# A change to a kernel

A Trainium2 kernel in Tile. Each change is traced through the code before it is run; then its result is given, and at the end why.

## The reference

~~~python
import jax, jax.numpy as jnp
from jax import lax
import numpy as np
D_MODEL = 1024
BATCH = 1
SEQ = 1024
DEPTH = 2
CHUNK = 64
N_A_LAYERS = DEPTH // 2
N_B_LAYERS = DEPTH - N_A_LAYERS
GMLP_BLOCK = 128
GMLP_WIDTH = D_MODEL
GMLP_GROUPS = 8
GMLP_GROUP_DIM = GMLP_WIDTH // GMLP_GROUPS
N_HEADS = 16
HEAD_DIM = D_MODEL // N_HEADS
LEFT_CHUNKS = 8
BAND = (LEFT_CHUNKS + 1) * CHUNK
PAD = LEFT_CHUNKS * CHUNK
REL_CLIP = 128
REL_SIZE = 2 * REL_CLIP + 1
D_FF = ((8 * D_MODEL // 3 + 127) // 128) * 128
CONV_WIDTH = 3
EPS = 1e-6
NEG_INF = -1e30
kernel_name = "hybrid_gmlp_chunkattn_yoco_convffn"
def rmsnorm(x, g):
    xf = x.astype(jnp.float32)
    y = xf * lax.rsqrt(jnp.mean(xf * xf, axis=-1, keepdims=True) + EPS)
    return (y * g.astype(jnp.float32)).astype(x.dtype)
def gmlp_mixer(h, w_in, v_norm_g, w_s, b_s, w_out):
    B, S, _ = h.shape
    z = jax.nn.gelu(h @ w_in)
    u, v = jnp.split(z, 2, axis=-1)
    v = rmsnorm(v, v_norm_g)
    pos_chunk = jnp.arange(GMLP_BLOCK) // CHUNK
    mask = pos_chunk[:, None] >= pos_chunk[None, :]
    w = jnp.where(mask[None], w_s, 0)
    v = v.reshape(B, S // GMLP_BLOCK, GMLP_BLOCK, GMLP_GROUPS, GMLP_GROUP_DIM)
    s = jnp.einsum('gij,bnjgc->bnigc', w, v) + b_s.T[None, None, :, :, None]
    out = u * s.reshape(B, S, GMLP_WIDTH)
    return out @ w_out
def chunk_attention(h, k, v, w_q, rel_bias, w_o):
    B, S, _ = h.shape
    nc = S // CHUNK
    scale = HEAD_DIM ** -0.5
    q = (h @ w_q).reshape(B, nc, CHUNK, N_HEADS, HEAD_DIM) * scale
    qc = jnp.moveaxis(q, 1, 0)
    kp = jnp.pad(k, ((0, 0), (PAD, 0), (0, 0), (0, 0)))
    vp = jnp.pad(v, ((0, 0), (PAD, 0), (0, 0), (0, 0)))
    qi = jnp.arange(CHUNK)[:, None]
    kj = jnp.arange(BAND)[None, :]
    rel_idx = jnp.clip(qi - kj + PAD, -REL_CLIP, REL_CLIP) + REL_CLIP
    bias = rel_bias[:, rel_idx].astype(jnp.float32)
    def one_chunk(args):
        c, qb = args
        start = c * CHUNK
        kb = lax.dynamic_slice_in_dim(kp, start, BAND, axis=1)
        vb = lax.dynamic_slice_in_dim(vp, start, BAND, axis=1)
        sc = jnp.einsum('bqhd,bkhd->bhqk', qb, kb).astype(jnp.float32) + bias
        valid = (start - PAD + jnp.arange(BAND)) >= 0
        sc = jnp.where(valid[None, None, None, :], sc, NEG_INF)
        p = jax.nn.softmax(sc, axis=-1).astype(vb.dtype)
        return jnp.einsum('bhqk,bkhd->bqhd', p, vb)
    o = lax.map(one_chunk, (jnp.arange(nc), qc))
    o = jnp.moveaxis(o, 0, 1).reshape(B, S, N_HEADS * HEAD_DIM)
    return o @ w_o
def conv_ffn(h, w_in, conv_w, conv_b, w_down):
    a = h @ w_in
    C = a.shape[-1]
    a = lax.conv_general_dilated(
        a, conv_w[:, None, :].astype(a.dtype), window_strides=(1,),
        padding=[(CONV_WIDTH - 1, 0)], dimension_numbers=('NWC', 'WIO', 'NWC'),
        feature_group_count=C) + conv_b
    up, gate = jnp.split(a, 2, axis=-1)
    return (jax.nn.silu(gate) * up) @ w_down
def setup_inputs(seed: int = 0) -> dict:
    key = jax.random.key(seed)
    ks = jax.random.split(key, 20)
    nrm = lambda k, shape, s: jax.random.normal(k, shape, jnp.float32) * s
    gain = lambda k, shape: 1.0 + nrm(k, shape, 0.02)
    HD = N_HEADS * HEAD_DIM
    return {
        "x": nrm(ks[0], (BATCH, SEQ, D_MODEL), 1.0),
        "a_norm_g": gain(ks[1], (N_A_LAYERS, D_MODEL)),
        "a_w_in": nrm(ks[2], (N_A_LAYERS, D_MODEL, 2 * GMLP_WIDTH), D_MODEL ** -0.5),
        "a_v_norm_g": gain(ks[3], (N_A_LAYERS, GMLP_WIDTH)),
        "a_w_s": nrm(ks[4], (N_A_LAYERS, GMLP_GROUPS, GMLP_BLOCK, GMLP_BLOCK), GMLP_BLOCK ** -0.5),
        "a_b_s": 1.0 + nrm(ks[5], (N_A_LAYERS, GMLP_GROUPS, GMLP_BLOCK), 0.01),
        "a_w_out": nrm(ks[6], (N_A_LAYERS, GMLP_WIDTH, D_MODEL), GMLP_WIDTH ** -0.5),
        "kv_norm_g": gain(ks[7], (D_MODEL,)),
        "w_kv": nrm(ks[8], (D_MODEL, 2 * HD), D_MODEL ** -0.5),
        "b_norm_g": gain(ks[9], (N_B_LAYERS, D_MODEL)),
        "b_w_q": nrm(ks[10], (N_B_LAYERS, D_MODEL, HD), D_MODEL ** -0.5),
        "b_rel_bias": nrm(ks[11], (N_B_LAYERS, N_HEADS, REL_SIZE), 0.5),
        "b_w_o": nrm(ks[12], (N_B_LAYERS, HD, D_MODEL), HD ** -0.5),
        "f_norm_g": gain(ks[13], (DEPTH, D_MODEL)),
        "f_w_in": nrm(ks[14], (DEPTH, D_MODEL, 2 * D_FF), D_MODEL ** -0.5),
        "f_conv_w": nrm(ks[15], (DEPTH, CONV_WIDTH, 2 * D_FF), CONV_WIDTH ** -0.5),
        "f_conv_b": nrm(ks[16], (DEPTH, 2 * D_FF), 0.01),
        "f_w_down": nrm(ks[17], (DEPTH, D_FF, D_MODEL), D_FF ** -0.5),
        "final_norm_g": gain(ks[18], (D_MODEL,)),
    }
def reference(x, a_norm_g, a_w_in, a_v_norm_g, a_w_s, a_b_s, a_w_out,
              kv_norm_g, w_kv, b_norm_g, b_w_q, b_rel_bias, b_w_o,
              f_norm_g, f_w_in, f_conv_w, f_conv_b, f_w_down, final_norm_g):
    B, S, _ = x.shape
    h = x
    k_shared = v_shared = None
    for l in range(DEPTH):
        if l < N_A_LAYERS:
            h = h + gmlp_mixer(rmsnorm(h, a_norm_g[l]), a_w_in[l], a_v_norm_g[l],
                               a_w_s[l], a_b_s[l], a_w_out[l])
        else:
            if l == N_A_LAYERS:
                kv = rmsnorm(h, kv_norm_g) @ w_kv
                k_shared, v_shared = jnp.split(kv, 2, axis=-1)
                k_shared = k_shared.reshape(B, S, N_HEADS, HEAD_DIM)
                v_shared = v_shared.reshape(B, S, N_HEADS, HEAD_DIM)
            j = l - N_A_LAYERS
            h = h + chunk_attention(rmsnorm(h, b_norm_g[j]), k_shared, v_shared,
                                    b_w_q[j], b_rel_bias[j], b_w_o[j])
        h = h + conv_ffn(rmsnorm(h, f_norm_g[l]), f_w_in[l], f_conv_w[l],
                         f_conv_b[l], f_w_down[l])
    return rmsnorm(h, final_norm_g)
_drawn_inputs = setup_inputs
def setup_inputs(seed=0):
    import zlib
    import numpy as np
    out = dict(_drawn_inputs(seed))
    spreads = {}
    factors = {'a_norm_g': 2.825,
     'a_v_norm_g': 6.2,
     'a_b_s': 8.0,
     'kv_norm_g': 8.0,
     'b_norm_g': 8.0,
     'f_norm_g': 3.267,
     'f_conv_b': 6.822,
     'final_norm_g': 8.412,
     'b_rel_bias': 3.492}
    for name, (base, spread) in spreads.items():
        noise = np.random.default_rng([zlib.crc32(name.encode()), seed]).standard_normal(out[name].shape)
        drawn = base * np.exp(spread * noise) if base else spread * noise
        out[name] = __import__('jax').numpy.asarray(drawn.astype(out[name].dtype))
    for name, factor in factors.items():
        out[name] = (out[name] * factor).astype(out[name].dtype)
    return out
~~~

## The kernel

This version passes the check below. Parts that the changes do not touch are left out, as marked.

~~~python
from contextlib import ExitStack
from itertools import cycle
import numpy as np
import concourse.bass as bass
import concourse.tile as tile
from concourse import mybir
from concourse._compat import with_exitstack
F32 = mybir.dt.float32
F32R = mybir.dt.float32r
AF = mybir.ActivationFunctionType
ALU = mybir.AluOpType
AX = mybir.AxisListType
PSUM = bass.MemoryType.PSUM
DRAM = bass.MemoryType.DRAM
P = 128
T = 1024
D = 1024
H = 512
KD = D // P
NB = T // P
FF = 2816
NF = FF // P
NP = NF // 2
NH = 16
START = 58
LAG = 2
EPS = 1e-6
NEG = -1e30
C_AG, C_VG, C_KVG, C_BG, C_FG = 0, 8, 16, 24, 32
C_CW = 48
C_CB = C_CW + 2 * 3 * 2 * NF
C_B256 = C_CB + 2 * 2 * NF
C_N = C_B256 + NH
def f32(ap):
    return ap.bitcast(F32)
@with_exitstack
def trunk(ctx: ExitStack, tc: tile.TileContext, x, a_win, a_wv, a_wst, a_bs, a_wout, w_kv, w_q, w_o,
          f_win, f_wdown, bias, cst, consts, fgain, out):
    nc = tc.nc
    V, S, G = nc.vector, nc.scalar, nc.gpsimd
# ... lines 41 to 43 left out
    def tick(n=H):
        clock[0] += max(n / 2400, 0.107) + 0.0025
        if inside[0]:
            return
        inside[0] = True
        while pending and pending[0][0] <= clock[0]:
            pending.pop(0)[2]()
        inside[0] = False
    def put_off(us, fn):
        pending.append((clock[0] + us, len(pending), fn))
        pending.sort(key=lambda e: e[0])
    def catch_up():
        while pending:
            pending.pop(0)[2]()
    cp = ctx.enter_context(tc.tile_pool(name="cp", bufs=1))
    yp = ctx.enter_context(tc.tile_pool(name="yp", bufs=16))
    wp = ctx.enter_context(tc.tile_pool(name="wp", bufs=4))
    dp = ctx.enter_context(tc.tile_pool(name="dp", bufs=1, space=DRAM))
    psum = {}
    def open_psum(n, bufs, small=4):
        psum["ctx"], psum["n"] = ExitStack(), n
        psum["a"] = psum["ctx"].enter_context(tc.tile_pool(name="pj", bufs=bufs, space=PSUM, reuse_waits="tile"))
        open_small(small)
    def open_small(bufs=4):
        psum["s"] = psum["ctx"].enter_context(tc.tile_pool(name="sm", bufs=bufs, space=PSUM, reuse_waits="tile"))
    raws = {}
    def open_raw(bufs):
        raws["ctx"] = ExitStack()
        raws["p"] = raws["ctx"].enter_context(tc.tile_pool(name="wr", bufs=bufs, reuse_waits="tile"))
    def new_raw(shape, name="raw"):
        return raws["p"].tile(shape, F32, tag="raw", name=name)
    def open_places():
        psum["ctx"], psum["turn"] = ExitStack(), ExitStack()
        psum["up"], psum["gate"] = [None] * 2, [None] * 2
        for i, ctx, side in ((0, "ctx", "right"), (1, "turn", "left")):
            pool = psum[ctx].enter_context(tc.tile_pool(name=f"pl{i}", bufs=1, space=PSUM, side=side, reuse_waits="tile"))
            for n in ("up", "gate"):
                psum[n][i] = pool.tile([P, T], F32, tag=n, name=n)
        psum["banks"] = cycle([psum["gate"][1][:, hs] for hs in halves])
    def close_psum():
        psum["ctx"].close()
    def psA(name):
        return psum["a"].tile([P, psum["n"]], F32, tag="ps", name=name)
    def psS(name):
        if "banks" in psum:
            return next(psum["banks"])
        return psum["s"].tile([P, H], F32, tag="ps", name=name)
    cc = cp.tile([P, C_N], F32, name="cc")
    ident = cp.tile([P, P], F32, name="ident")
    ones = cp.tile([P, P], F32, name="ones")
    mhalf = cp.tile([P, NB], F32, name="mhalf")
# ... lines 95 to 98 left out
    def col(c):
        return cc[:, c:c + 1]
    def split(hi, lo, src, eng=V):
        behind[S] = S.copy(hi, src)
        return eng.tensor_tensor(lo, src, f32(hi), op=ALU.subtract)
    class Halves:
        def __init__(self, tiles):
            self.tiles = [t.rearrange("p (k c) -> p k c", c=P) for t in tiles]
        def __getitem__(self, i):
            return self.tiles[i[1] // 4][i[0], i[1] % 4, i[2]]
    def new_w():
        return wp.tile([P, H], F32R, tag="whi", name="whi"), wp.tile([P, H], F32R, tag="wlo", name="wlo")
    def load_w(src, gain=None, pool=None, new=None, lo=None):
# ... lines 112 to 116 left out
        if pool:
            w = tuple(pool.tile([P, T], F32R, tag=n, name=n).rearrange("p (k c) -> p k c", c=P) for n in ("whi", "wlo"))
# ... lines 119 to 124 left out
    def proj(ps, w, xs):
        for _ in products(ps, w, xs, range(KD), KD - 1):
            pass
# ... lines 128 to 143 left out
    halves = [slice(0, H), slice(H, T)]
    def rstd_of(sums, n, pool):
        v = pool.tile([P, NB], F32, tag="st", name="st")
        r = pool.tile([P, NB], F32, tag="st", name="st")
        behind["mean"] = V.tensor_scalar(v[:, :n], sums, 1.0 / D, EPS, op0=ALU.mult, op1=ALU.add)
        behind[G] = G.tensor_tensor(r[:, :n], v[:, :n], mhalf[:, :n], op=ALU.pow)
        return r
    def spread(r, pool):
        dg = pool.tile([P, 4, P], F32, tag="f", name="dg")
        V.tensor_tensor(dg, ident.unsqueeze(1).broadcast_to([P, 4, P]),
                        r[:, 0:4].unsqueeze(2).broadcast_to([P, 4, P]), op=ALU.mult)
        bc = psS("bc")
        nc.tensor.matmul(bc, ones, dg.rearrange("p a b -> p (a b)"), start=True, stop=True)
        return bc
    accs = [2]
    def square_sum(acc, h, m, pool, cs=slice(0, H), apart=False):
        if m < 2:
            acc.append(pool.tile([P, H], F32, tag="acc", name="acc", bufs=accs[0]))
            S.activation(acc[m], h, AF.Square)
            return
        sq = pool.tile([P, H], F32, tag="f", name="sq")
# ... lines 165 to 173 left out
    def rstd_rows(acc, pool, then, cs=slice(0, H)):
        pt = psS("pm")
        sums = [acc[0][:, cs], *([acc[1][:, cs]] if len(acc) > 2 and cs.start else []), *acc[2:]]
        n = (cs.stop - cs.start) // P
        for k, a in enumerate(sums):
            for i in range(n):
                nc.tensor.matmul(pt[:, i:i + 1], a[:, i * P:(i + 1) * P], ones[:, 0:1], start=k == i == 0,
                                 stop=k == len(sums) - 1, skip_group_check=True)
                tick(0)
        then(rstd_of(pt[:, :n], n, pool))
    def new_y():
        return yp.tile([P, H], F32R, tag="yh", name="yh"), yp.tile([P, H], F32R, tag="yl", name="yl")
    def norm_tile(h, bc, k, gain, pool):
        y = pool.tile([P, H], F32, tag="f", name="y")
        if gain is None:
            V.tensor_tensor(y, h, bc, op=ALU.mult)
        else:
            V.scalar_tensor_tensor(y, h, col(gain + k), bc, op0=ALU.mult, op1=ALU.mult)
        yh, yl = new_y()
        lo = split(yh, yl, y, V if k % 2 else G)
        if k == KD - 1:
            behind[V] = lo
        return yh, yl
    class Row:
        def __init__(self, parts):
            self.parts = parts
        def __getitem__(self, i):
            t = i[1].start // H
            return self.parts[t][i[0], i[1].start - t * H:i[1].stop - t * H]
    def new_h(pool):
        q = {jt: pool.tile([P, 4, H], F32, name="h%d%d" % jt) for jt in ((0, 1), (1, 0), (1, 1), (0, 0))}
        return q, [Row([q[k // 4, t][:, k % 4, :] for t in range(2)]) for k in range(KD)]
    def norm(h, acc, t, gain, ys):
        def scale(r):
            bc = spread(r, npl)
            def tile_k(k):
                ys[t][k] = norm_tile(h[k][:, halves[t]], bc, k, gain, npl)
            for k in range(KD):
                put_off(0.9 * k, lambda k=k: tile_k(k))
        put_off(8.5, lambda: rstd_rows(acc, npl, lambda r: put_off(2.9 if t else 6.0, lambda: scale(r))))
    LEFT = {1: "A11", 2: "A12", 3: "S4", 4: "A22", 5: "S1", 6: "S2", 7: "S3"}
    RIGHT = {1: "B11", 2: "B21", 3: "B22", 4: "T4", 5: "T1", 6: "T2", 7: "T3"}
    tpool, late = {}, []
    def new_x():
        return {n: [None] * 4 for n in ("B12", *RIGHT.values())}
    def new_t():
        return tuple(tpool["p"].tile([P, H], F32R, tag=n, name=n) for n in ("th", "tl"))
    def norm_first(h, acc, gain, X):
        def scale(r):
            bc = spread(r, npl)
            def tile_k(k):
                y = h[k][:, halves[0]]
                V.scalar_tensor_tensor(y, y, col(gain + k), bc, op0=ALU.mult, op1=ALU.mult)
                X["B21" if k >= 4 else "B11"][k % 4] = b = new_y()
                split(*b, y, V if k % 2 else G)
            for k in range(KD):
                put_off(0.9 * k, lambda k=k: tile_k(k))
        put_off(4.0, lambda: rstd_rows(acc, npl, lambda r: put_off(6.0, lambda: scale(r))))
# ... lines 232 to 234 left out
            def ys_of(k):
                return [[h[i][:, hs] for hs in halves] for i in (k, k + 4)]
            def part(n, k, new, y, eng=V):
                X[n][k] = b = new()
                split(*b, y, eng)
            def row(work, parts):
                for k, fn in enumerate(work):
                    fn(k)
                    if k:
                        parts(k - 1)
                parts(len(work) - 1)
            def scaled(k):
                y = h[k][:, halves[1]]
                V.scalar_tensor_tensor(y, y, col(gain + k), bc, op0=ALU.mult, op1=ALU.mult)
            def t1(k):
                (y11, y12), _ = ys_of(k)
                V.tensor_tensor(y11, y12, y11, op=ALU.subtract)
            def t2(k):
                (y11, y12), (y21, y22) = ys_of(k)
                V.tensor_tensor(y12, y22, y12, op=ALU.subtract)
                V.tensor_tensor(y22, y22, y11, op=ALU.subtract)
                G.tensor_tensor(y21, y21, y22, op=ALU.subtract)
# ... lines 257 to 264 left out
    def product(ps, w, xs, first):
        wh, wl = (a.rearrange("p (k c) -> p k c", c=P) for a in w)
        for k in range(4):
            while xs[k] is None:
                pending.pop(0)[2]()
            nc.tensor.matmul(ps, wh[:, k, :], xs[k][0], start=first and k == 0, stop=False, skip_group_check=True)
            tick()
            nc.tensor.matmul(ps, wl[:, k, :], xs[k][0], start=False, stop=False, skip_group_check=True)
            tick()
        for k in range(4):
            nc.tensor.matmul(ps, wh[:, k, :], xs[k][1], start=False, stop=k == 3, skip_group_check=True)
            tick()
    def block_sum(A, n, new, eng):
        if n not in A:
            a, b, op = {"S1": ("A21", "A22", ALU.add), "S2": ("S1", "A11", ALU.subtract),
                        "S3": ("A11", "A21", ALU.subtract), "S4": ("A12", "S2", ALU.subtract)}[n]
            a, b = block_sum(A, a, new, eng), block_sum(A, b, new, eng)
            A[n] = new()
            eng.tensor_tensor(A[n], a, b, op=op)
        return A[n]
    h_ctx = ExitStack()
    hp = h_ctx.enter_context(tc.tile_pool(name="hp", bufs=1, side="right", reuse_waits="tile"))
    npool_ctx = ExitStack()
    npl = npool_ctx.enter_context(tc.tile_pool(name="npl", bufs=3, side="right", reuse_waits="tile"))
    h_all, h = new_h(hp)
    hsave = [dp.tile([KD, P, T], F32, name=f"hsave{i}") for i in range(3)]
    open_psum(H, 4)
    open_raw(3)
    X = new_x()
    with tc.tile_pool(name="a1", bufs=1, reuse_waits="tile") as a1, \
            tc.tile_pool(name="a2", bufs=2, reuse_waits="tile") as a2, \
            tc.tile_pool(name="a8", bufs=8, reuse_waits="tile") as a8:
        ws = a1.tile([P, KD, 2 * P], F32R, name="ws")
        bsb = a1.tile([P, KD, P], F32, name="bsb")
        def load_x(t):
            st = a2.tile([P, 4], F32, tag="xst", name="xst")
            st2 = a2.tile([P, 4, 2], F32, tag="xst2", name="xst2")
            xs = [[a8.tile([P, H], F32, tag="x", name="xt") for j in range(2)] for i in range(4)]
            def load(i, j):
                return nc.sync.dma_start(xs[i][j], x[t * H + i * P:t * H + (i + 1) * P, halves[j]])
            def transpose(k, ps):
                for i in range(4):
                    nc.tensor.transpose(ps[:, i * P:(i + 1) * P], xs[i][k // 4][:, (k % 4) * P:(k % 4 + 1) * P], ident)
                    tick(0)
                (V.tensor_copy if k % 2 else S.copy)(h[k][:, halves[t]], ps)
            def transpose_block(i, j, ps, copy):
                for k in range(4):
                    nc.tensor.transpose(ps[:, k * P:(k + 1) * P], xs[i][j][:, k * P:(k + 1) * P], ident)
                    tick(0)
                copy(h_all[j, t][:, :, i * P:(i + 1) * P], ps.rearrange("p (k c) -> p k c", c=P))
            def part(k, c0=0, c1=H):
                hk = h[k][:, t * H + c0:t * H + c1]
                if ys[t][k] is None:
                    ys[t][k] = new_y()
                yh, yl = (y[:, c0:c1] for y in ys[t][k])
                hi = S.activation(yh, hk, AF.Copy, scale=col(C_AG + k))
                V.scalar_tensor_tensor(yl, hk, col(C_AG + k), f32(yh), op0=ALU.mult, op1=ALU.subtract)
                return hi
            def stats():
                for i in range(4):
                    for j in range(2):
                        junk = npl.tile([P, H], F32, tag="f", name="sq")
                        S.activation(junk, xs[i][j], AF.Square, accum_out=st2[:, i, j:j + 1])
                V.tensor_reduce(st, st2, axis=AX.X, op=ALU.add)
                return rstd_of(st, 4, npl)
            return load, transpose, transpose_block, part, stats
        def first_rstd(r):
            rb = a2.tile([P, H], F32, tag="rb", name="rb")
            S.copy(rb, spread(r, npl))
            return rb
        class Columns:
            def __init__(self, c):
                self.cs, self.w, self.raw = halves[c], [None] * KD, {}
            def load(self, k, raw=None):
                raw = new_raw([P, 2, H]) if raw is None else raw
                nc.sync.dma_start(raw, a_wv[k * P:(k + 2) * P, self.cs].rearrange("(j p) c -> p j c", p=P))
                self.raw[k], self.raw[k + 1] = raw[:, 0, :], raw[:, 1, :]
            def split(self, k, w=None):
                self.w[k] = w or new_y()
                split(*self.w[k], self.raw[k])
            def early(self, k):
                self.load(k)
                for j in range(2):
                    self.split(k + j, new_w())
        def by_tile(ps, lhs, rhs):
            for k in range(KD):
                while rhs(k) is None:
                    pending.pop(0)[2]()
                (ah, al), (bh, bl) = lhs(k), rhs(k)
                for i, (a, b) in enumerate(((ah, bh), (ah, bl), (al, bh))):
                    nc.tensor.matmul(ps, a, b, start=k == i == 0, stop=k == KD - 1 and i == 2)
                    tick()
        def gate(t, r, rb, cols, between):
            vst = a2.tile([P, 4, 2], F32, tag="vst", name="vst")
            vms = a2.tile([P, 4], F32, tag="vms", name="vms")
            vs, vr = [None] * 2, []
            for c in range(2):
                vs[c] = a2.tile([P, 4, H], F32, tag="v", name="v")
                for n in range(4):
# ... lines 364 to 377 left out
                    junk = npl.tile([P, H], F32, tag="f", name="sq")
# ... lines 379 to 382 left out
            def spatial(g, u):
                vn = npl.tile([P, H], F32, tag="f", name="vn")
                G.tensor_tensor(vn.rearrange("p (n c) -> p n c", c=P), vs[g // 4][:, :, g % 4 * P:(g % 4 + 1) * P],
                                vr[0][:, 0:4].unsqueeze(2).broadcast_to([P, 4, P]), op=ALU.mult)
                vh = a2.tile([P, H], F32R, tag="vh", name="vh")
                vl = a2.tile([P, H], F32R, tag="vl", name="vl")
                split(vh, vl, vn)
                put_off(1.5 + 1.5 * (g == 0), lambda: mix(g, u, vh, vl))
            def mix(g, u, vh, vl):
                s = a2.tile([P, H], F32, tag="s", name="s")
# ... lines 393 to 405 left out
                gh = yp.tile([P, H], F32R, tag="yh", name="gh")
                gl = yp.tile([P, H], F32R, tag="yl", name="gl")
                split(gh, gl, s, G)
                gs[g] = (gh, gl)
            for g in range(KD):
# ... lines 411 to 413 left out
                u = a2.tile([P, H], F32, tag="u", name="u")
# ... lines 415 to 438 left out
        with tc.manual_schedule(engines={mybir.EngineType.Activation, mybir.EngineType.DVE}):
# ... lines 440 to 450 left out
            for k in (2, 4, 6):
                cols[0].load(k, None if k < 6 else a2.tile([P, 4, H], F32, tag="v", name="raw")[:, 0:2, :])
# ... lines 453 to 457 left out
        def load_ws():
            wsf = new_raw([P, KD, P], "wsf")
            nc.sync.dma_start(wsf, a_wst)
            with tc.issue_after(loaded.ins):
                nc.sync.dma_start(bsb, a_bs.partition_broadcast(P))
            G.memset(wsf[64:P, :, 0:64], 0.0)
            split(ws[:, :, 0:P], ws[:, :, P:], wsf)
        def rest(c, n):
            if c == n == 0:
                def block(i):
                    for j in range(2):
                        transpose_block(i, j, psS("xT"), V.tensor_copy if j else S.copy)
                    for k in range(KD):
                        hi = part(k, i * P, (i + 1) * P)
                    if i == 3:
                        with tc.issue_after(hi.ins):
                            rs.append(stats())
                for i in range(1, 4):
                    put_off(1.5 * i, lambda i=i: block(i))
            if (c, n) == (1, 0):
                load_ws()
            if (c, n) == (1, 1):
                rb0.append(first_rstd(rs[0]))
        gs = gate(0, lambda: rs[0], rb0, cols, rest)
        load, transpose, _, part, stats = load_x(1)
        for j in range(2):
            for i in range(4):
                load(i, j)
        catch_up()
        rs.append(stats())
        for k in range(KD):
            put_off(2.0 * k, lambda k=k: (transpose(k, psS("xT")), part(k)))
        put_off(16, lambda: rb1.append(first_rstd(rs[1])))
        cols = [Columns(c) for c in range(2)]
        def room():
            cols[0].early(0)
            for k in (2, 4, 6):
                cols[0].load(k)
                for j in range(2):
                    put_off(0.65 * (k + j - 1), lambda k=k + j: cols[0].split(k))
        acc = out_a(0, gs, room)
        catch_up()
        gs = gate(1, lambda: rs[1], rb1, cols, lambda c, n: None)
        catch_up()
        norm_first(h, acc, C_FG, X)
        acc = out_a(1, gs)
# ... lines 504 to 506 left out
    def ffn(l, X):
        gs = {n: dp.tile([P, NP, H], F32, name=f"g{n}{l}") for n in RIGHT.values()}
        ds = {f"S{i}": dp.tile([P, NP, H], F32, name=f"dS{i}{l}") for i in range(1, 5)}
# ... lines 510 to 512 left out
        tpool["p"] = left.enter_context(tc.tile_pool(name=f"tp{l}", bufs=12, reuse_waits="tile"))
        f = {"a": left.enter_context(tc.tile_pool(name=f"fa{l}", bufs=4, reuse_waits="tile"))}
        right = ExitStack()
        rings = {n: cycle([h_all[jt][:, k:k + w, :].rearrange("p k c -> p (k c)") for k in range(0, 4, w)])
                 for n, jt, w in (("s", (0, 0), 1), ("t", (1, 1), 1), ("ds", (1, 0), 1), ("d", (0, 1), 2))}
        def open_right():
            catch_up()
            npool_ctx.close()
            f["S"] = right.enter_context(tc.tile_pool(name=f"fS{l}", bufs=4, side="right", reuse_waits="tile"))
# ... lines 522 to 527 left out
        for j in range(3, NF):
            steps += [(j - (p == 4), p, None) for p in (1, 4, 5, 6, 2, 7, 3)]
        steps.append((NF - 1, 4, None))
        blocks, ready, due = {}, [], []
        state = [{"ps": [psum[n][j % 2] for n in ("up", "gate")], "a": [None, None]} for j in range(NF)]
        def load(j):
            raw = [new_raw([P, KD, P]) for _ in range(2)]
            for i in range(2):
                behind["load"] = nc.sync.dma_start(raw[i], f_win[l, i * NF + j])
            flat = [r.rearrange("p k c -> p (k c)") for r in raw]
            blocks[j] = {f"A{i + 1}{k + 1}": flat[i][:, halves[k]] for i in range(2) for k in range(2)}
        def make():
            n = len(ready)
            j, p, x = steps[n]
            if n in shared:
                ready.append(ready[shared[n]])
                return
            if j not in blocks:
                load(j)
                if j > 2 and j % 2:
                    due.append(j // 2 - 1)
                if j == NF - 1:
                    due.append(j // 2)
            src = block_sum(blocks[j], p if x else LEFT[p], lambda: f["S"].tile([P, H], F32, tag="S", name="S"), V)
            w = new_w()
            split(*w, src)
            ready.append(w)
        def keep(ps):
            s = next(rings["s"])
            behind["s"] = S.copy(s, ps)
            return s
        def conv(j, part):
            src, c = state[j]["ps"][part], part * NF + j
            cw = C_CW + (l * 3) * 2 * NF + c
            state[j]["a"][part] = a = f["a"].tile([P, T], F32, tag="a", name="a")
            S.activation(a, src, AF.Identity, bias=col(C_CB + l * 2 * NF + c), scale=col(cw + 2 * 2 * NF))
            for d in (1, 2):
                V.scalar_tensor_tensor(a[:, d:], src[:, :T - d], col(cw + (2 - d) * 2 * NF), a[:, d:],
                                       op0=ALU.mult, op1=ALU.add)
        def gated(j):
# ... lines 568 to 574 left out
            B = {"B11": b11, "B21": b21, "B22": b22}
# ... lines 576 to 578 left out
            for n, b in B.items():
                nc.sync.dma_start(gs[n][:, q, :], b)
        def down_sums(q):
            rows = [next(rings["d"]) for _ in range(2)]
            with tc.issue_after(behind["load"].ins):
                for i in range(2):
                    nc.sync.dma_start(rows[i], f_wdown[l, (2 * q + i) * P:(2 * q + i + 1) * P, :])
            A = {f"A{n + 1}{k + 1}": rows[k][:, halves[n]] for n in range(2) for k in range(2)}
            for n in ds:
                nc.sync.dma_start(ds[n][:, q, :], block_sum(A, n, lambda: next(rings["ds"]), G))
        for n, (j, p, x) in enumerate(steps):
            if n == plain - 3:
                open_right()
            while len(ready) < min(n + 4, len(steps)) and (len(ready) <= plain or n >= plain - 3):
                make()
            st = state[j]
# ... lines 595 to 606 left out
            ready[n] = True
            while due and not late:
                down_sums(due.pop(0))
            (u1, u2), (g1, g2) = ([ps[:, hs] for hs in halves] for ps in st["ps"])
            product({1: u1, 2: u1, 3: u2, 4: g1, 5: u2, 6: g2, 7: g2}[p], w, X[RIGHT[p]], p in (1, 5))
# ... lines 612 to 615 left out
            elif p == 6:
                st["s2"] = keep(g2)
            if late and p in (1, 5, 6):
                with tc.issue_after(behind["s"].ins):
                    for _ in range(2):
# ... lines 621 to 633 left out
    def down(l, gs, ds, hold, after):
        wd = f_wdown[l].rearrange("(q e p) c -> p q e c", e=2, p=P)
        with tc.tile_pool(name=f"dx{l}", bufs=4, reuse_waits="tile") as dx, \
                tc.tile_pool(name=f"du{l}", bufs=2, side="right", reuse_waits="tile") as du, ExitStack() as entry:
# ... lines 638 to 640 left out
            ready, raw, sets = [], {}, [0]
            end = 4 if l else 1
            def load(p, q):
                n = min(2, NP - q)
                g, d = (dx.tile([P, 2, H], F32, tag="raw", name="raw") if (sets[0] % 4 >= 2) != (sets[0] >= 20) else new_raw([P, 2, H])
                        for _ in range(2))
                sets[0] += 1
                src = {1: wd[:, q:q + n, 0, halves[0]], 2: wd[:, q:q + n, 1, halves[0]],
                       4: wd[:, q:q + n, 1, halves[1]]}
                with tc.issue_after(behind["down"].ins) if sets[0] > 1 else ExitStack():
                    nc.sync.dma_start(d[:, :n, :], src[p] if p in src else ds[LEFT[p]][:, q:q + n, :])
                    behind["down"] = nc.sync.dma_start(g[:, :n, :], gs[RIGHT[p]][:, q:q + n, :])
                for i in range(n):
                    raw[p, q + i] = d[:, i, :], g[:, i, :]
            def make():
# ... lines 656 to 660 left out
                if l and len(ready) == len(steps) - 1:
                    w = tuple(du.tile([P, H], F32R, tag=n, name=n, bufs=1) for n in ("wlh", "wll"))
# ... lines 663 to 671 left out
            def whole(p, m, ps, cs=slice(0, H), sums=None):
                (h11, h12), (h21, h22) = ([h[i][:, hs] for hs in halves] for i in (m, m + 4))
                if p == 1:
                    s1[m] = du.tile([P, H], F32, tag="s1", name="s1", bufs=4)
                    S.copy(s1[m], ps)
                    return
                if p in (6, 7):
                    u = du.tile([P, H], F32, tag="u", name="u")
# ... lines 680 to 689 left out
            for n, (p, q) in enumerate(steps):
# ... lines 691 to 699 left out
                if n > len(steps) - end:
                    continue
                def tiles(m, todo, cs=slice(0, H)):
                    ps, ms = bank[b][m], slice(m * P, (m + 1) * P)
                    for k in todo:
                        q = steps[k][1]
                        (wh, wl), (xh, xl) = ready[k]
                        for i, (w, x) in enumerate(((wh, xh), (wl, xh), (wh, xl))):
                            nc.tensor.matmul(ps[:, cs], w[:, ms], x[:, cs], start=q == i == 0 and p in (1, 6, 5, 4),
                                             stop=q == NP - 1 and i == 2, skip_group_check=True)
                            tick(cs.stop - cs.start)
                    return ps
# ... lines 712 to 733 left out
    def open_h(l):
        nonlocal h_ctx, h_all, h
        h_ctx = ExitStack()
        hp = h_ctx.enter_context(tc.tile_pool(name="hb", bufs=1, side="right", reuse_waits="tile"))
        h_all, h = new_h(hp)
        open_n(l)
    def open_n(l):
        nonlocal npool_ctx, npl
        npool_ctx = ExitStack()
        npl = npool_ctx.enter_context(tc.tile_pool(name=f"nd{l}", bufs=3, side="right", reuse_waits="tile"))
# ... lines 744 to 750 left out
    osave = dp.tile([2, KD, P, T], F32, name="osave")
    rows = [(slice(0, 64), slice(64, P)), (slice(64, P), slice(0, 64))]
    def weights(p, what, pool=None):
        return load_w(w_q[p] if what == "q" else w_kv[p + (KD if what == "v" else 0)],
                      C_BG if what == "q" else C_KVG, pool)
    bt_ctx, b0_ctx = ExitStack(), ExitStack()
    bt = bt_ctx.enter_context(tc.tile_pool(name="bt", bufs=2, reuse_waits="tile"))
    b0 = b0_ctx.enter_context(tc.tile_pool(name="b0", bufs=1, reuse_waits="tile"))
    QE, QS, KM, KS = ([b0.tile([P, T], F32R, name=f"{n}0")] for n in ("qe", "qs", "km", "ks"))
    def constant_rows(c, places):
        oth = rows[c][1]
        for tl, off in ((QE[c], P), (KM[c], P + T)):
            for hs in halves:
                e = places()
                nc.sync.dma_start(e[oth], consts[oth, off + hs.start:off + hs.stop])
                S.copy(tl[oth, hs], e[oth])
    parts = {}
    def operand(p, what, w, t):
        hs = halves[t]
        if t == 0:
            if what == "v":
                parts[p, what] = [b1.tile([P, NB, 64], F32R, tag=f"v{n}", name=f"v{n}") for n in ("hi", "lo")]
            else:
                parts[p, what] = [bt.tile([P, T], F32R, tag=f"t{n}", name=f"t{n}") for n in ("hi", "lo")]
# ... lines 775 to 786 left out
        else:
            vT = b2.tile([P, H], F32, tag="vT", name="vT")
            S.copy(vT, ps)
            put_off(1.2, lambda: transpose_v(vT, t, hi, lo))
    def stage(hd, cs=slice(0, T)):
        p, c = divmod(hd, 2)
        own, oth = rows[c]
        q, k = parts[p, "q"], parts[p, "k"]
        if cs.start == 0:
            G.memset(f32(QE[c][own.stop % P:own.stop % P + 1, :]), 0.0)
        for dst, src in ((KM[c][own], k[0]), (QE[c][own], q[0]), (QS[c][own], q[0]), (QS[c][oth], q[1]),
                         (KS[c][own], k[1]), (KS[c][oth], k[0])):
            nc.sync.dma_start(f32(dst[:, cs]), f32(src[own, cs]))
    def first(what, t):
        for _ in operand(0, what, None, t):
            pass
    wv_ctx = ExitStack()
    wv = wv_ctx.enter_context(tc.tile_pool(name="wv", bufs=1, reuse_waits="tile"))
# ... lines 805 to 809 left out
    constant_rows(0, lambda: wv.tile([P, H], F32, tag="e", name="e", bufs=4))
# ... lines 811 to 826 left out
    LAST = KD - 1
    os_ = [[None] * KD, [None] * KD]
    def psO(name):
        return psum["a"].tile([P, H], F32, tag="po", name=name)
    def psP(name):
        return psum["a"].tile([P, H], F32, tag="pr", name=name)
    def load_o(k, t):
        os_[t][k] = oh, ol = new_y()
        nc.sync.dma_start(f32(oh), osave[0, k, :, halves[t]])
        behind["o"] = nc.sync.dma_start(f32(ol), osave[1, k, :, halves[t]])
    hr = []
    with tc.tile_pool(name="b1", bufs=1, reuse_waits="tile") as b1, \
            tc.tile_pool(name="b2", bufs=2, reuse_waits="tile") as b2, \
            tc.tile_pool(name="b3", bufs=3, reuse_waits="tile") as b3:
        for place, n in ((QE, "qe"), (QS, "qs"), (KM, "km"), (KS, "ks")):
            place.append(b1.tile([P, T], F32R, name=f"{n}1"))
        VH, VL = ([b1.tile([P, NB, P], F32R, name=f"{n}{c}") for c in range(2)] for n in ("vh", "vl"))
        constant_rows(1, lambda: b2.tile([P, H], F32, tag="o", name="e"))
# ... lines 845 to 848 left out
        def heads():
            order = [(p, what) for p in range(1, KD) for what in ("q", "k", "v")]
            w = weights(*order[0])
            for n, (p, what) in enumerate(order):
                nw = weights(*order[n + 1]) if n + 1 < len(order) else None
                for t in range(2):
                    yield from operand(p, what, w, t)
                w = nw
        def transpose_v(vT, t, hi, lo):
            pt = psS("vtr")
            for i in range(4):
                nc.tensor.transpose(pt[:, i * P:(i + 1) * P], vT[:, i * P:(i + 1) * P], ident)
            ns = slice(t * 4, t * 4 + 4)
            ptv = pt.rearrange("p (n c) -> p n c", c=P)
            for c, vh, vl in ((0, VH[0][:, ns, 0:64], VL[0][:, ns, 0:64]), (1, hi[:, ns, :], lo[:, ns, :])):
                src = ptv[:, :, rows[c][0]]
                S.copy(vh, src)
                V.tensor_tensor(vl, src, f32(vh), op=ALU.subtract)
        def stage_v(p):
            for dst, src in zip((VH[1], VL[1]), parts[p, "v"]):
                nc.sync.dma_start(f32(dst[:, :, 64:P]), f32(src))
        class Max:
            def __init__(self, hd):
                self.hd, self.c = hd, hd % 2
                self.bt = b2.tile([P, 512], F32, tag="bias", name="bias")
                nc.sync.dma_start(self.bt, bias[hd])
                self.ma = b2.tile([P, NB], F32, tag="ma", name="ma")
                self.mb = b2.tile([P, NB], F32, tag="mb", name="mb")
            def block(self, b):
# ... lines 878 to 884 left out
                junk = b1.tile([P, 2 * P], F32, tag="junk", name="junk")
# ... lines 886 to 892 left out
                if b == NB - 1:
                    V.scalar_tensor_tensor(mb[:, 2:], ma[:, 2:], col(C_B256 + self.hd), mb[:, 2:], op0=ALU.add, op1=ALU.max)
            def row(self):
                row = 64 if self.c == 0 else 0
                ps = psS("mr")
                nc.tensor.transpose(ps[0:NB, 0:P], self.mb, ident)
                tick(0)
                mr = b2.tile([NB, P], F32R, tag="mr", name="mr")
                S.copy(mr, ps[0:NB, 0:P])
                nc.sync.dma_start(f32(QE[self.c][row:row + 1, :]), f32(mr))
        marks = [None] * 3
        class Head:
            def __init__(self, hd, bt, done):
                self.hd, self.c, self.bt, self.done = hd, hd % 2, bt, done
                self.po = [None, None]
                self.p = {}
            def score(self, kb):
                c, bt = self.c, self.bt
                nq = min(5, NB - kb)
                n2 = min(2, nq)
                ks = slice(kb * P, (kb + 1) * P)
                q0 = kb * P
                pf = b3.tile([P, 5 * P], F32, tag="p", name="p")
                n2 *= P
                n = nq * P
                def product(a, b):
                    ps = psS("st")[:, :b - a]
                    cols = slice(q0 + a, q0 + b)
                    nc.tensor.matmul(ps, KM[c][:, ks], QE[c][:, cols], start=True, stop=False)
                    tick(b - a)
                    nc.tensor.matmul(ps, KS[c][:, ks], QS[c][:, cols], start=False, stop=True)
                    tick(b - a)
                    return ps
                near = product(0, n if nq <= 4 else n2)
                marks[0] = V.tensor_tensor(pf[:, :n2], near[:, :n2], bt[:, :n2], op=ALU.add)
                S.activation(pf[:, :n2], pf[:, :n2], AF.Exp)
                if nq > 2:
                    far = near[:, n2:] if nq <= 4 else product(n2, n)
                    S.activation(pf[:, n2:n], far, AF.Exp, bias=col(C_B256 + self.hd))
                ph = b3.tile([P, 5 * P], F32R, tag="ph", name="ph")
                pl = b3.tile([P, 5 * P], F32R, tag="pl", name="pl")
                marks[1] = S.copy(ph[:, :n], pf[:, :n])
                marks[2] = G.tensor_tensor(pl[:, :n], pf[:, :n], f32(ph[:, :n]), op=ALU.subtract)
                self.p[kb] = (ph, pl)
# ... lines 937 to 956 left out
        class Pair:
            def __init__(self, p):
                self.p = p
                self.o, self.den = [None, None], [None, None]
            def done(self, c, t, po):
                own, oth = rows[c]
                if c == 0:
                    self.o[t] = b2.tile([P, H], F32, tag="o", name="o")
                    self.den[t] = b2.tile([P, H], F32, tag="den", name="den")
# ... lines 966 to 969 left out
                o, den, p = self.o[t], self.den[t], self.p
                if p == LAST:
                    os_[t][p] = oh, ol = new_y()
                else:
                    oh, ol = (b1.tile([P, H], F32R, tag=n, name=n) for n in ("oh", "ol"))
                def piece(i):
                    cs = slice(i * P, (i + 1) * P)
                    with tc.issue_after(marks[0].ins):
                        V.reciprocal(den[:, cs], den[:, cs])
                    V.tensor_tensor(o[:, cs], o[:, cs], den[:, cs], op=ALU.mult)
                    if i == 3:
                        split(oh, ol, o)
                        if p < LAST:
                            nc.sync.dma_start(osave[0, p, :, halves[t]], f32(oh))
                            nc.sync.dma_start(osave[1, p, :, halves[t]], f32(ol))
                for i in range(4):
                    put_off(0 if p == LAST else (5.0 if t == 0 else 20.0 if p < LAST - 1 else 0.5) + 2.0 * i, lambda i=i: piece(i))
        for t in range(2):
            first("v", t)
        catch_up()
        close_psum()
        open_psum(H, 2)
        mx = Max(0)
        for b in range(NB):
            put_off(4.0 + 0.8 * b, lambda b=b: mx.block(b))
        put_off(11.2, mx.row)
        fill = heads()
        early = 0
        while pending or early < START:
            next(fill)
            early += 1
        def output(todo):
            for m, load, bank in todo:
                w = load()
                ps = bank("wo")
                yield from products(ps, w, os_[0], range(LAST), None)
                outs.append((m, w, ps))
        outs, head, waiting, ws = [], None, [], {}
        loads = [0, 2, 8, 10, 11, 12]
        mid, end = {2: (0,), 3: (2,), 4: (4,), 5: (6,)}, {2: (1,), 3: (3,), 4: (5,), 5: (7,)}
        for s in range(NH * NB):
            hd, i = divmod(s, NB)
            p, c = divmod(hd, 2)
            if i == 0:
                if c == 0:
                    pair = Pair(p)
                head = Head(hd, mx.bt, pair.done)
                mx = None
            n = 11 if s % 16 < 9 else 7
            if s % 16 == 9:
                n = 144 - 9 * 11 - 6 * 7
            if p == 0:
                n = (144 - early) * (s + 1) // 16 - (144 - early) * s // 16
            if p == LAST:
                if c == i == 0:
                    for _ in fill:
                        pass
                    catch_up()
                n = 5
                if c == 0 and i == LAG:
                    for k in range(LAST):
                        load_o(k, 0)
                    todo = [(m, lambda m=m: ws.pop(m), psP if m < 2 else psS) for m in range(6)]
                    fill = output(todo[:3])
                if s - LAST * 2 * NB in loads:
                    m = loads.index(s - LAST * 2 * NB)
                    with ExitStack() as after:
                        for ins in marks:
                            after.enter_context(tc.issue_after(ins.ins))
                        ws[m] = load_w(w_o[m]) if m < 2 else load_w(w_o[m], new=new_y, lo=G)
            if s == NH * NB - 6:
                for i2 in range(4):
                    place = f32(bt.tile([P, T], F32R, tag=("thi", "tlo")[i2 % 2], name="hr"))
                    for j in range(2):
                        hr.append(place[:, halves[j]])
                        with tc.issue_after(behind["o"].ins):
                            nc.sync.dma_start(hr[-1], hsave[1][2 * i2 + j, :, halves[0]])
            head.score(i)
            waiting.append((head, i))
            if i == c and hd + 1 < NH:
                stage(hd + 1)
            if i == LAG and c == 0:
                stage_v(p)
            for _ in range(n // 2):
                next(fill, None)
            if hd + 1 < NH:
                if i == 1:
                    mx = Max(hd + 1)
                for b in mid.get(i, ()):
                    mx.block(b)
                if i == 6:
                    put_off(0.5, mx.row)
            if len(waiting) > LAG:
                h0, b = waiting.pop(0)
                h0.value(b)
            for _ in range(n - n // 2):
                next(fill, None)
            if mx:
                for b in end.get(i, ()):
                    mx.block(b)
        for _ in fill:
            pass
        fill = output(todo[3:])
        for h0, b in waiting:
            for _ in range(14):
                next(fill)
            h0.value(b)
        for _ in fill:
            pass
        catch_up()
    b0_ctx.close()
    open_h("b")
    X = new_x()
    with tc.tile_pool(name="wo", bufs=KD - 2, reuse_waits="tile") as wop:
        ws = [w for _, w, _ in outs] + [load_w(w_o[m], pool=wop) for m in range(6, KD)]
        for t in range(2):
            acc = []
            for m in range(KD):
                if t == 0 and m < len(outs):
                    ps = outs[m][2]
                    for _ in products(ps, ws[m], os_[0], [LAST], LAST):
                        pass
                    if m == 5:
                        for k in range(LAST):
                            load_o(k, 1)
                        ws[2:6] = [load_w(w_o[i], pool=wop, lo=G) for i in range(2, 6)]
                        for k in range(KD):
                            nc.sync.dma_start(h[k][:, halves[1]], hsave[1][k, :, halves[1]])
                else:
                    ps = psP("wo")
                    proj(ps, ws[m], os_[t])
                V.tensor_tensor(h[m][:, halves[t]], ps, h[m][:, halves[1]] if t else hr[m], op=ALU.add)
                nc.sync.dma_start(hsave[2][m, :, halves[t]], h[m][:, halves[t]])
                square_sum(acc, h[m][:, halves[t]], m, npl)
            (norm_second if t else norm_first)(h, acc, C_FG + KD, X)
# ... lines 1105 to 1108 left out
    def back(n, i, j):
        ps = psS("fin")
        c0 = n * H + i * P
        for k in range(4):
            nc.tensor.transpose(ps[:, k * P:(k + 1) * P], h[4 * j + k][:, c0:c0 + P], ident)
            tick(0)
        return ps
    def store(n, i, j, o, queue=nc.sync):
        queue.dma_start(out[n * H + i * P:n * H + (i + 1) * P, halves[j]], o)
    def new_o():
        return yp.tile([P, H], F32, tag="yh", name="o")
    gained = []
    def final(n, acc, cs=slice(0, H)):
        if not fg:
            for j in range(2):
                fg.append(yp.tile([P, H], F32, tag="yl", name="fg"))
                nc.scalar.dma_start(fg[j], fgain[halves[j]].partition_broadcast(P))
        i0, blocks = cs.start // P, range(cs.start // P, cs.stop // P)
        def rows(r, i, j):
            ps, o = back(n, i, j), new_o()
            with tc.issue_after(behind["h"].ins):
                V.scalar_tensor_tensor(o, ps, r[:, i - i0:i - i0 + 1], fg[j], op0=ALU.mult, op1=ALU.mult)
            store(n, i, j, o)
        def gain(i):
            ps = back(1, i, 1)
            gained.append(new_o())
            V.tensor_tensor(gained[i], ps, fg[1], op=ALU.mult)
        def scaled(r):
            for i in blocks:
                S.mul(gained[i], gained[i], r[:, i - i0:i - i0 + 1])
                store(1, i, 1, gained[i], nc.scalar if i0 else nc.sync)
                put_off(4.0, lambda i=i: rows(r, i, 0))
        if n:
            put_off(1.6 if i0 else 2.6, lambda: rstd_rows(acc, npl, scaled, cs))
        else:
            put_off(8.5, lambda: rstd_rows(acc, npl, lambda r: [
# ... lines 1145 to 1154 left out
def _pack(w):
    return w.reshape(KD, P, -1, P).transpose(2, 1, 0, 3)
def _cols(v):
    return v.reshape(-1, P).T
# ... lines 1159 to 1171 left out
def _bias(rb):
    i, j = np.arange(P)[:, None], np.arange(2 * P)[None, :]
    clip = lambda d: np.clip(d, -128, 128) + 128
    return np.concatenate([rb[:, clip(j - i)], rb[:, clip(i + P - j)]], axis=2)
# ... lines 1176 to 1199 left out
def kernel(**inputs):
# ... lines 1201 to 1204 left out
    for name, a in arrays_of(inputs).items():
        a = np.ascontiguousarray(a)
        arrays[f"in_{name}"] = a
        args.append(nc.dram_tensor(f"in_{name}", a.shape, mybir.dt.from_np(a.dtype), kind="ExternalInput").ap())
    args.append(nc.dram_tensor("out_0", (T, D), F32, kind="ExternalOutput").ap())
# ... lines 1210 to 1214 left out
~~~

## The check

Each version is built for the chip and then run in the instruction-level simulator with its race detector on. The run must end, and the outputs must be finite and agree with the reference within bounds. A version can fail by a data race, a semaphore race, a deadlock, NaN or inf, wrong values, a read of memory that it has not written, or a refusal by the build. The simulator fills memory that was never written with NaN and refuses most reads of bytes that still belong to an earlier tile. Tile gives a tile its slot at its first write; tiles of one tag take their slots in the order in which the code first writes them, while other ready work may be reordered; a deadlock over slots is found when the kernel is built.

## Change 1, to the kernel above

~~~diff
--- before.py
+++ after.py
@@ -1,5 +1,5 @@
 from contextlib import ExitStack
-from itertools import cycle
+from itertools import chain, cycle
 import numpy as np
 import concourse.bass as bass
 import concourse.tile as tile
@@ -544,10 +544,10 @@
                 return
             if j not in blocks:
                 load(j)
-                if j > 2 and j % 2:
-                    due.append(j // 2 - 1)
+                if j > 2 and j % 2 == 0:
+                    due.append(j // 2 - 2)
                 if j == NF - 1:
-                    due.append(j // 2)
+                    due.extend((j // 2 - 1, j // 2))
             src = block_sum(blocks[j], p if x else LEFT[p], lambda: f["S"].tile([P, H], F32, tag="S", name="S"), V)
             w = new_w()
             split(*w, src)
@@ -980,10 +980,12 @@
                     if i == 3:
                         split(oh, ol, o)
                         if p < LAST:
-                            nc.sync.dma_start(osave[0, p, :, halves[t]], f32(oh))
-                            nc.sync.dma_start(osave[1, p, :, halves[t]], f32(ol))
+                            put_off(2.5 if p < LAST - 1 else 0, store)
+                def store():
+                    nc.sync.dma_start(osave[0, p, :, halves[t]], f32(oh))
+                    nc.sync.dma_start(osave[1, p, :, halves[t]], f32(ol))
                 for i in range(4):
-                    put_off(0 if p == LAST else (5.0 if t == 0 else 20.0 if p < LAST - 1 else 0.5) + 2.0 * i, lambda i=i: piece(i))
+                    put_off(0 if p == LAST else ((5.0, 22.0) if p < LAST - 1 else (2.0, 0.5))[t] + (1.2 if t else 2.0) * i, lambda i=i: piece(i))
         for t in range(2):
             first("v", t)
         catch_up()
@@ -1006,7 +1008,7 @@
                 outs.append((m, w, ps))
         outs, head, waiting, ws = [], None, [], {}
         loads = [0, 2, 8, 10, 11, 12]
-        mid, end = {2: (0,), 3: (2,), 4: (4,), 5: (6,)}, {2: (1,), 3: (3,), 4: (5,), 5: (7,)}
+        mid, end = {2: (1,), 3: (3,), 4: (5,), 5: (7,)}, {1: (0,), 2: (2,), 3: (4,), 4: (6,)}
         for s in range(NH * NB):
             hd, i = divmod(s, NB)
             p, c = divmod(hd, 2)
@@ -1015,22 +1017,18 @@
                     pair = Pair(p)
                 head = Head(hd, mx.bt, pair.done)
                 mx = None
-            n = 11 if s % 16 < 9 else 7
-            if s % 16 == 9:
-                n = 144 - 9 * 11 - 6 * 7
+            n = (6 if c else 12) + (1 - 2 * c if i == 0 else 0)
+            if p == LAST - 1 and c:
+                n = 6 if i < 4 else 3
             if p == 0:
                 n = (144 - early) * (s + 1) // 16 - (144 - early) * s // 16
             if p == LAST:
-                if c == i == 0:
-                    for _ in fill:
-                        pass
-                    catch_up()
                 n = 5
-                if c == 0 and i == LAG:
+                if c == 0 and i == LAG + 1:
                     for k in range(LAST):
                         load_o(k, 0)
                     todo = [(m, lambda m=m: ws.pop(m), psP if m < 2 else psS) for m in range(6)]
-                    fill = output(todo[:3])
+                    fill = chain(fill, output(todo[:3]))
                 if s - LAST * 2 * NB in loads:
                     m = loads.index(s - LAST * 2 * NB)
                     with ExitStack() as after:
@@ -1046,9 +1044,9 @@
                             nc.sync.dma_start(hr[-1], hsave[1][2 * i2 + j, :, halves[0]])
             head.score(i)
             waiting.append((head, i))
-            if i == c and hd + 1 < NH:
+            if i == 0 and hd + 1 < NH:
                 stage(hd + 1)
-            if i == LAG and c == 0:
+            if i == (LAG if p < LAST else 5) and c == 0:
                 stage_v(p)
             for _ in range(n // 2):
                 next(fill, None)
~~~

### Trace

1. The hunks in order.
 - The import gains `chain`.
 - `make`: the `j` at which `due` gets a `q`. This touches ring "d" in `h_all[0, 1]`, ring "ds", and the DRAM tiles `ds`.
 - `done`: the two `osave` DMAs move into a deferred `store`. Delays become (5.0, 22.0), (2.0, 0.5), with spacing 2.0 or 1.2. This touches `oh`/`ol` (b1, one slot) and `o`/`den` (b2, two slots).
 - `mid`/`end`: when `Max.block` runs.
 - `n`: fill matmuls per step. The drain and `catch_up` at the start of the last pair go. `load_o` moves to i = 3. `fill` becomes a chain.
 - `stage(hd + 1)` always at i = 0. `stage_v` at i = 5 for the last pair.

2. `due`: NF = 22, NP = 11. The new code appends at j = 4, 6, ..., 20 the values 0, 1, ..., 8, and at j = 21 the values 9 and 10. The old code gave 0..8 at j = 3..19 and 9, 10 at j = 21. The set is again 0..10, each once. Column j = 21 is first made about eleven steps before the end of `steps`, so `while due and not late` still has steps left. The guard `not late` is unchanged, so ring rows are taken under the same condition. `down_sums` reads only `f_wdown`, never block j.

3. Names in `done`: `store` is defined in `done` after `piece` but before any `put_off` that can call `piece`, so the closure finds it. The later `store(n, i, j, o)` of `trunk` is shadowed only there.

4. Fill count. Each operand half has 8 x 3 = 24 products, so a pair has 144, as the old constant says. Pair 0 gives 144 in total with `early`. Pairs 1..5 give 12*8 + 1 = 97 for c = 0 and 5 + 42 = 47 for c = 1, which is 144. Pair 6 gives 97 + 24 + 12 = 133, leaving 11.

5. `stage(2p + 2)` now runs at c = 1, i = 0, before that step's fill. Are q and k of pair p + 1 complete? They take 96 products; 97 calls have been made, so the generator has resumed past the last product of k. In pair 0, with early = 58, 43 + 58 = 101 calls have been made. The tail of `operand` for q and k is left out; a deferral there cannot be seen. The overwritten `KM[0]`, `QE[0]`, `QS[0]`, `KS[0]` were last read by `head.score(7)` of the c = 0 head, one step earlier. The first `Max.block` on the new rows comes at the end of i = 1, after the memset and the copies.

6. `Max`: blocks now run 0 (end of 1), 1, 2 (i = 2), ..., 7 (mid of 5), in rising order with all eight present. `mx.row` is put off 0.5 at i = 6. Even with n = 3 the value and score ticks of i = 6 and 7 exceed 0.5 us before the next head scores, so the QE row is set first.

7. The V operands of pair 7. The t = 0 post-code comes on call 121, the last of i = 3 in head 13. The t = 1 half has 11 products left: five at s = 112, five at 113, one at 114. The next call at s = 114 runs `S.copy(vT, ps)` and defers `transpose_v` by 1.2 us. `stage_v(7)` reads `parts[7, "v"]` at s = 117, two full steps on. `VH[0]` blocks 4..7 are first read by `value(4)` of head 14 at s = 118. `VH[1]` is first read for head 15 at s = 122. Each writer precedes its reader. The new i = 5 is what makes this hold; at i = 2 the call would have come before the last product.

8. Weight slots with the drain gone. `wp` has four slots per tag: (7, k) holds two and (7, v) two. `load_w(w_o[0])` at s = 112 takes those of k, finished long before. `load_w(w_o[1])` at s = 114 is coded before product 144, which still reads the v weights. Does a slot cycle arise? The new `whi` waits for the release, which waits for product 144. That product needs only the v weights, the normalised input and its open PSUM tile; none comes from `w_o[1]`. The `issue_after` edges point at earlier `marks`. The scores coded before product 144 need PSUM tiles freed by earlier reads on VectorE and ScalarE. PE work can therefore proceed and free the slot: a late wait, no cycle.

9. `load_o(k, 0)` at s = 115 takes `new_y` slots that held the normalised input. Its last reader, product 144, is at s = 114, so the order is right.

10. The same `load_o` reads `osave[:, 6, :, halves[0]]`, and no `catch_up` now guarantees the store. With `done` taken at block 3 (the body of `value` is left out), `done(1, 0)` of pair 6 comes at s = 109. The last piece is due 2.0 + 6.0 = 8.0 us later and `put_off(0, store)` fires in the same `while` of `tick`. Clock from there to s = 115:
 - fill: 2 + 3 + 3 + 5 + 5 + 1 = 19 products x 0.2158 = 4.10;
 - scores: 0.219 + 0.219 + 3 x 0.544 = 2.07;
 - values of blocks 4..7 and of head 14's block 0, at three products: about 2.77;
 - one row transpose 0.11, three Max blocks at least 0.33.
 The sum is about 9.4 against 8.0. Two products per value instead of three would still leave about 8.5. The store is coded first, with a margin of roughly 1.4 us.

11. `oh`/`ol` have one slot, and `store` is now later than the split. Could the next split be coded before it? For t = 0 the store is at 11.0 + 2.5 = 13.5 us, while the t = 1 split comes 25.6 us after a later `done`. For t = 1 the store is at 28.1 us. The next pair's t = 0 split needs its `done` twelve steps on (about 33 us) plus 5 + 6 us, or 2 + 6 us for pair 6. Every store precedes the next write.

12. `o`/`den`, two slots: `done(0, 1)` of pair p + 1 reuses `o[1]` of pair p, whose last piece is at 22 + 3.6 = 25.6 us. Between them lie 6 + 72 + 5 + 3 = 86 products, 18.6 us. Scores add 3.4, values about 5.4, and eight Max blocks and a row at least 1.0, giving about 28.3. The old code had 88 products against 26.0, nearly the same margin. For pair 6 to 7 the last piece is at 4.1 us, well inside eight steps.

13. The chained `fill`: the old generator is exhausted at s = 114, so `output` starts at s = 115. It pops `ws[0]` (loaded at 112), `ws[1]` on call 22 at s = 119 (loaded at 114), and `ws[2]` on call 43 at s = 123 (loaded at 120). Thirteen steps of 5 give 65 calls for 63 products. The "pr" tiles for m = 0 and 1 come after both v tiles have been evacuated. The three entries of `outs` keep their order, and the later `next(fill)` calls need 28 of 63.

14. Weighing: the riskiest new access is the `osave` read in `load_o(k, 0)` without `catch_up`, closed by `((5.0, 22.0) if p < LAST - 1 else (2.0, 0.5))[t]` together with the tick sum of step 10. Next is the coded order of `w_o[1]` before product 144, closed by the absence of a dependency back. What remains open is in `value` and the tail of `operand`. No fault follows from the printed lines; the forecast is a pass.

Verdict before the run: it passes the check (chance of passing: 82 in 100).

### Result

The version passed the check. It also gave the right result on a Trainium2 chip.

## Why change 1 passed

A near version produced NaN or inf:

~~~text
NonfiniteError: osave_8146 has 65536 nan elements, 100%
~~~

From that version to this one:

~~~diff
--- before.py
+++ after.py
@@ -986,5 +986,5 @@
                     nc.sync.dma_start(osave[1, p, :, halves[t]], f32(ol))
                 for i in range(4):
-                    put_off(0 if p == LAST else (5.0 if t == 0 else 22.0 if p < LAST - 1 else 0.5) + (1.2 if t else 2.0) * i, lambda i=i: piece(i))
+                    put_off(0 if p == LAST else ((5.0, 22.0) if p < LAST - 1 else (2.0, 0.5))[t] + (1.2 if t else 2.0) * i, lambda i=i: piece(i))
         for t in range(2):
             first("v", t)
~~~

The weakest place is the read of `osave` for pair 6, half 0, in `load_o(k, 0)` at `i == LAG + 1` of the last pair. The change removes the `catch_up()` that used to flush deferred work there, so the store must be emitted by the model clock alone. By the code, `done(1, 0)` of pair 6 comes at s = 109 (if block 3 calls it; `value` is partly left out) and the load at s = 115. About 10.1 us of ticks lie between. The passing line gives 2.0 + 2.0 * 3 = 8.0 us, and `put_off(..., store)` with 0 then fires, so the store precedes the load in the program and Tile orders the two.

The near version has 5.0 for every t = 0 before the last pair, hence 5.0 + 6.0 = 11.0 us, past the load. The load is then emitted first and reads DRAM that nothing has written. The message fits: `osave` all NaN over 65536 elements, which is 128 x 512, one `[P, H]` plane half. The message does not name the index, but the two versions differ only in the delay for `p == LAST - 1` and `t == 0`, which is pair 6, half 0. The deciding rule is that Tile derives its waits from the accesses already traced: a read emitted before its write has no write to wait for.

The trace in hindsight. The forecast was right. Step 10 decided it. Its 19 products and 2.07 us of scores recount correctly; its total near 9.4 leaves out the t = 1 products of block 3's `value` (0.65) and a second tick of Max block 2 (0.11), so it is near 10.1, and the near version's 11.0 us falls on the wrong side of that total, as the message shows. Two more steps are false in a number. Step 11 puts the twelve steps to the next t = 0 `done` at about 33 us; 110 products (23.7), scores (5.2) and values at three products each (8.0) give about 37 before the Max blocks, so the margin is larger than stated and the order stands. Step 12 says "The old code had 88 products against 26.0"; the old schedule gives 6 + 77 + 1 = 84. The new 86 against 25.6 is therefore slightly more margin, and the conclusion stands. Step 10 rested on the left-out body of `value`, and steps 5 and 7 on the tail of `operand`. The pass settles the doubts about the late `w_o[1]` slot and the early `stage`.

To carry over. When a flush such as `catch_up()` is removed and a store is deferred by a model clock, sum the ticks from the deferral to the first emitted read of those bytes and compare them with the whole delay, last piece included.
